# A change to a kernel

A Trainium2 kernel in Tile for eight cores. Each change is traced through the code before it is run; then its result is given, and at the end why.

## The inputs

From the reference program:

~~~python
D_MODEL = 1024
BATCH = 1
SEQ = 512
DEPTH = 2
N_META = 16
CHUNK = 128
PAD = CHUNK - N_META
EPS = 1e-6
SSD_HEADS = 16
SSD_HEAD_DIM = 64
SSD_D_INNER = SSD_HEADS * SSD_HEAD_DIM
SSD_GROUPS = 2
SSD_HEADS_PER_GROUP = SSD_HEADS // SSD_GROUPS
SSD_STATE = 128
SSD_CONV = 4
SSD_CONV_CH = SSD_D_INNER + 2 * SSD_GROUPS * SSD_STATE
MLA_HEADS = 16
MLA_NOPE = 64
MLA_ROPE = 32
MLA_V = 64
MLA_Q_RANK = 384
MLA_KV_RANK = 256
ROPE_BASE = 10000.0
IN_SPLITS = (SSD_D_INNER, SSD_CONV_CH, SSD_HEADS, MLA_Q_RANK, MLA_KV_RANK, MLA_ROPE)
D_IN = sum(IN_SPLITS)
AB_WIDTH = SSD_D_INNER + MLA_HEADS * MLA_V
LRU_WIDTH = 1280
LRU_BLOCKS = 10
LRU_BLOCK = LRU_WIDTH // LRU_BLOCKS
LRU_CONV = 4
LRU_C = 8.0
D_FF = 4 * D_MODEL
N_EVEN = (DEPTH + 1) // 2
N_ODD = DEPTH // 2
kernel_name = 'hybrid_ssd_mla_rglru_sandwich_meta'
~~~

The reference program's inputs, by name, type and shape, before any split over the cores:

~~~text
x: bfloat16 [1, 512, 1024]
meta_tokens: bfloat16 [16, 1024]
mix_pre_g: bfloat16 [2, 1024]
mix_post_g: bfloat16 [2, 1024]
mlp_pre_g: bfloat16 [2, 1024]
mlp_post_g: bfloat16 [2, 1024]
w_up: bfloat16 [2, 1024, 4096]
w_down: bfloat16 [2, 4096, 1024]
w_in: bfloat16 [1, 1024, 3248]
ssd_conv_w: bfloat16 [1, 4, 1536]
ssd_conv_b: bfloat16 [1, 1536]
ssd_dt_bias: bfloat16 [1, 16]
ssd_a_log: bfloat16 [1, 16]
ssd_d: bfloat16 [1, 16]
ssd_norm_g: bfloat16 [1, 1024]
mla_q_norm_g: bfloat16 [1, 384]
mla_w_q_up: bfloat16 [1, 384, 1536]
mla_kv_norm_g: bfloat16 [1, 256]
mla_w_kv_up: bfloat16 [1, 256, 2048]
w_out_ab: bfloat16 [1, 2048, 1024]
rg_w_x: bfloat16 [1, 1024, 1280]
rg_w_y: bfloat16 [1, 1024, 1280]
rg_conv_w: bfloat16 [1, 4, 1280]
rg_conv_b: bfloat16 [1, 1280]
rg_w_a: bfloat16 [1, 10, 128, 128]
rg_b_a: bfloat16 [1, 1280]
rg_w_i: bfloat16 [1, 10, 128, 128]
rg_b_i: bfloat16 [1, 1280]
rg_lambda: bfloat16 [1, 1280]
rg_w_out: bfloat16 [1, 1280, 1024]
~~~

## The kernel

This version passes the check below. Parts that the changes do not touch are left out, as marked.

~~~python
import numpy as np
import ml_dtypes
from concourse import mybir
import concourse.bass as bass
F32 = mybir.dt.float32
BF = mybir.dt.bfloat16
AF = mybir.ActivationFunctionType
ALU = mybir.AluOpType
AX = mybir.AxisListType
G8 = [list(range(8))]
EPS = 1e-6
ALL = ("core_a", "core_b", "hbm")
NEG = -1e30
def input_shard_spec():
    return {
        "w_up": (None, None, ALL),
        "w_down": (None, ALL, None),
        "mla_w_q_up": (None, None, ALL),
        "mla_w_kv_up": (None, None, ALL),
        "ssd_norm_g": (None, ALL),
        "ssd_dt_bias": (None, ALL),
        "ssd_a_log": (None, ALL),
        "ssd_d": (None, ALL),
    }
# ... lines 25 to 36 left out
        sg = -1.0 if j < 16 else 1.0
# ... lines 38 to 81 left out
def kernel(tc, ins, outs):
# ... lines 83 to 92 left out
    TE, V, S, GP, SY = nc.tensor, nc.vector, nc.scalar, nc.gpsimd, nc.sync
    NT = [272, 256]
    NN = [34, 32]
    BASE = [0, 272]
    CH = [[(0, 16), (16, 128), (144, 128)], [(0, 128), (128, 128)]]
    from contextlib import ExitStack
    with ExitStack() as es:
        wp = es.enter_context(tc.sbuf_pool(name="wp", bufs=1))
        xp = es.enter_context(tc.sbuf_pool(name="xp", bufs=1))
        kp = es.enter_context(tc.sbuf_pool(name="kp", bufs=2))
        pp = es.enter_context(tc.psum_pool(name="pp", bufs=1))
        banks = [pp.tile([128, 512], F32, name=f"bk{i}", bufs=1) for i in range(8)]
        slots = {"mm": [banks[i][:, :] for i in range(6)],
                 "ss": [banks[7][:, 128 * i:128 * i + 128] for i in range(4)]}
# ... lines 107 to 109 left out
        def ps(tag, dt=F32):
            fr = slot_free[tag]
            i = min((f, i) for i, f in enumerate(fr) if f is not None)[1]
            fr[i] = None
            t = slots[tag][i]
            t = t.bitcast(BF) if dt == BF else t[:, :]
            owner_of[id(t)] = (tag, i, t)
            return t
        def free(t):
            tag, i, _ = owner_of.pop(id(t))
            slot_free[tag][i] = now[0]
        def slot_time(tag):
            return min((f for f in slot_free[tag] if f is not None), default=None)
        T = {}
        HOP = 0.15
        LAT = {"P": 0.2, "A": 0.17, "V": 0.15, "G": 0.6}
        def rq(eng):
            def f(dur, *deps, ps=None, st=None):
                return (eng, dur, deps, ps, st)
            return f
        rP, rA, rV, rG = rq("P"), rq("A"), rq("V"), rq("G")
        def key(k):
            return ("K", k)
        efree = {"P": 0.0, "A": 0.0, "V": 0.0, "G": 0.0}
        actset = ["natural_log_exp_and_others"]
        LNEXP = "natural_log_exp_and_others"
        GELU = "gelu_apprx_tanh_and_others"
        tasks = []
        def spawn(gen, prio=0.0):
            t = {"g": gen, "prio": prio, "req": None}
            tasks.append(t)
            advance(t, None)
        def advance(t, val):
            try:
                t["req"] = t["g"].send(val)
            except StopIteration:
                t["req"] = None
                tasks.remove(t)
        def warm(gap):
            n = int(WARM * gap / 0.066)
            for _ in range(n // 4):
                TE.matmul(banks[6][:, :], lhsT=junk[:, 0:128], rhs=junk[:], start=True, stop=True)
            for _ in range(n % 4):
                TE.matmul(banks[6][:, 0:128], lhsT=junk[:, 0:128], rhs=junk[:, 0:128], start=True, stop=True)
        WARM = 0.9
# ... lines 155 to 194 left out
        def rcopy(dv, da, *deps):
            return rV(dv, *deps) if max((efree["V"],) + deps) + dv <= max((efree["A"],) + deps) + da else rA(da, *deps)
        def do_copy(rqst, dst, src):
            if rqst[0] == "V":
                return V.tensor_copy(dst, src)
            return act(dst, src, AF.Identity)
        SILU = "silu_and_others"
# ... lines 202 to 204 left out
        xr = xp.tile([82, 1024], BF, name="xr", tag="fo")
        x = ins["x"]
        offA = nc.s_assert_within(SY.snap(34 * pid - 16 * ((pid + 7) // 8)), 0, 222, skip_runtime_bounds_check_because="34*pid-16 for pid>0, 0 for pid 0")
        sel = wp.tile([82, 66], BF, name="sel")
        P0 = wp.tile([16, 128], BF, name="P0")
        P1 = wp.tile([114, 128], BF, name="P1")
        P2 = wp.tile([80, 128], BF, name="P2")
        cb = wp.tile([128, 7 * 128], BF, name="cb")
        psel = wp.tile([128, 88], BF, name="psel")
        sp2 = wp.tile([2, 3], BF, name="sp2")
        sm = wp.tile([2, 388], F32, name="sm")
        cf = wp.tile([128, 384], F32, name="cf")
# ... lines 217 to 235 left out
        ones_t = wp.tile([128, 128], BF, name="ones")
        V.memset(ones_t[:], 1.0)
        ones = ones_t[:]
        junk = wp.tile([128, 512], BF, name="junk")
        V.memset(junk[:], 0.0)
        nones_t = wp.tile([128, 128], BF, name="nones")
# ... lines 242 to 254 left out
        def wload(o, i, depth=2):
# ... lines 256 to 262 left out
            if after is not None:
                tc.add_manual_dep(d.ins, after.ins.name,
# ... lines 265 to 267 left out
        def kload(name, cols, w=128, tag=None):
            t = wp.tile([128, 8, w], BF, name=name, tag=tag or name)
            wload(t[:], win[0, :, cols].rearrange("(k p) f -> p k f", p=128), 6)
            return t
# ... lines 272 to 275 left out
        w_B = wp.tile([128, 8, 128], BF, name="w_B", tag="win1")
        w_C = wp.tile([128, 8, 128], BF, name="w_C", tag="win2")
        w_xs = wp.tile([128, 8, 128], BF, name="w_xs", tag="win0")
        w_z = wp.tile([128, 8, 128], BF, name="w_z", tag="win3")
        qraw = wp.tile([128, 3, 192], BF, name="qraw")
        kvraw = wp.tile([128, 2, 2, 128], BF, name="kvraw")
        tq = wp.tile([128, 528], F32, name="tq")
        kct = wp.tile([128, 2, 528], F32, name="kct")
        V.memset(kct[0:96], 0.0)
        wo = wp.tile([128, 2, 1024], BF, name="wo")
        wm = [wp.tile([128, 8192], BF, name=f"wm{l}", tag=f"wm{l}") for l in range(2)]
        wup = [w[:, 0:4096].rearrange("p (k f) -> p k f", k=8) for w in wm]
        wdn = [w[:, 4096:8192].rearrange("p (k f) -> p k f", k=4) for w in wm]
        rga = wp.tile([128, 2, 128], BF, name="rga")
        rgi = wp.tile([128, 2, 128], BF, name="rgi")
        rgo = wp.tile([128, 2, 1024], BF, name="rgo")
        rgx, rgy = [], []
        coff = {k: SY.snap(v) for k, v in dict(B=2048 + grp, C=2304 + grp, xs=1024 + p128, wo1=1024 + p128, blk=8 + pid % 2).items()}
        def win_load(t, cols):
            wload(t[:], win[0, :, cols].rearrange("(k p) f -> p k f", p=128), 4)
        def load_mlp(l):
            us = ins["w_up"][l].rearrange("(k p) f -> p k f", p=128)
            ds_ = ins["w_down"][l].rearrange("(k p) f -> p k f", p=128)
            for k in range(0, 8, 4):
                wload(wup[l][:, k:k + 4], us[:, k:k + 4])
            for k in range(0, 4, 2):
                wload(wdn[l][:, k:k + 2], ds_[:, k:k + 2])
        def first_loads():
            win_load(w_B, bass.ds(coff["B"], 128))
            win_load(w_C, bass.ds(coff["C"], 128))
        def second_loads():
# ... lines 307 to 316 left out
            SY.dma_start(out=P2[0:40, :], in_=rgp)
            for j, nm in enumerate(("rg_conv_b", "rg_b_a", "rg_b_i", "rg_lambda")):
                SY.dma_start(out=P2[40 + 10 * j:50 + 10 * j, :], in_=ins[nm].rearrange("l (a p) -> (l a) p", p=128))
        def rg_loads():
            blkid = (pid, coff["blk"])
            for b in range(2):
                rgx.append(wp.tile([128, 8, 128], BF, name=f"rgx{b}", tag=f"win{b}"))
                rgy.append(wp.tile([128, 8, 128], BF, name=f"rgy{b}", tag=f"win{2 + b}"))
            for b, off in enumerate((p128, blk2)):
                wload(rgx[b][:], ins["rg_w_x"][0, :, bass.ds(off, 128)].rearrange("(k p) f -> p k f", p=128))
                wload(rgy[b][:], ins["rg_w_y"][0, :, bass.ds(off, 128)].rearrange("(k p) f -> p k f", p=128))
                wload(rga[:, b, :], ins["rg_w_a"][0, bass.ds(blkid[b], 1), :, :].rearrange("o p f -> (o p) f"))
                wload(rgi[:, b, :], ins["rg_w_i"][0, bass.ds(blkid[b], 1), :, :].rearrange("o p f -> (o p) f"))
                wload(rgo[:, b, :], ins["rg_w_out"][0, bass.ds(off, 128), :])
            load_mlp(1)
        def allgather(dst, src, stream, pattern="R p f -> S p R f"):
            with tc.collective(replica_groups=G8, shared_outs=[dst], sems=1, stream=stream) as cc:
                (recv,) = cc.sems
                inc = cc.remote_dma_broadcast_einops(dst, src, remote_sem=recv, repeat=pattern)
                cc.wait_inc(recv, inc, acquire=[dst])
        def reducescatter(dst, src, stream):
            with tc.collective(replica_groups=G8, shared_outs=[dst], shared_ins=[src], sems=1, stream=stream) as cc:
                (recv,) = cc.sems
                inc = cc.remote_dma_broadcast_einops(dst, src, remote_sem=recv, reduce="R p S f -> S p f", op=ALU.add)
                cc.wait_inc(recv, inc, acquire=[dst], acquire_for_writing=[src])
        cst = wp.tile([128, 4], F32, name="cst")
        V.memset(cst[:, 0:1], EPS)
        V.memset(cst[:, 1:2], float(-0.5 * np.log(96.0)))
        V.memset(cst[:, 2:3], float(np.log(0.5)))
        eps_c, lsc_c, lhalf_c = cst[:, 0:1], cst[:, 1:2], cst[:, 2:3]
        one2 = wp.tile([2, 128], F32, name="one2")
        V.memset(one2[:], 1.0)
        ones8 = wp.tile([8, 128], F32, name="ones8")
        V.memset(ones8[:], 1.0)
        hl = wp.tile([128, 2], F32, name="hl")
        V.memset(hl[:], 0.0)
        par0 = wp.tile([128, 16], F32, name="par0")
        par = wp.tile([128, 88], F32, name="par")
        wq = wp.tile([128, 3, 2, 128], BF, name="wq")
        wk = wp.tile([128, 2, 2, 128], BF, name="wk")
        V.memset(wk[:], 0.0)
        wv = wp.tile([128, 2, 2, 64], BF, name="wv")
        dg = wp.tile([128, 3, 4, 128], BF, name="dg")
        rdg = wp.tile([128, 2, 4, 128], BF, name="rdg")
        kT = wp.tile([128, 2, 528], BF, name="kT")
        VB = []
        for c in range(5):
            t = wp.tile([128, 256], BF, name=f"VB{c}")
# ... lines 365 to 367 left out
        for s in range(2):
            for c in range(len(CH[s])):
                t = wp.tile([128, 256], BF, name=f"xdtp{s}{c}")
                V.memset(t[:, 64:128], 0.0)
                xdtp[s].append(t)
        prevp = wp.tile([128, 256], BF, name="prevp")
        V.memset(prevp[:, 64:128], 0.0)
        prevf = wp.tile([128, 2, 64], F32, name="prevf")
        def heads(t, L):
            return t[0:L, :].rearrange("p (h f) -> p h f", h=2)[:, :, 0:64]
        def padded(t, L, h):
            return t[0:L, 64 * h:64 * h + 128]
        halo = [wp.tile([128, 3, 3 + NT[s]], BF, name=f"cv{s}") for s in range(2)]
        V.memset(halo[0][:, :, 0:3], 0.0)
        rhalo = [wp.tile([128, 2, 3 + NT[s]], BF, name=f"rcv{s}") for s in range(2)]
        V.memset(rhalo[0][:, :, 0:3], 0.0)
        s2f = wp.tile([2, 4], F32, name="s2f")
        ea2 = wp.tile([2, 4], F32, name="ea2")
        abc = wp.tile([128, 2], F32, name="abc")
        dcol = wp.tile([128, 1], F32, name="dcol")
        lamc = wp.tile([128, 6, 2], F32, name="lamc")
        cl = wp.tile([128, 2, 2], F32, name="cl")
        hb = wp.tile([128, 2, 2], F32, name="hb")
        hT = [wp.tile([128, 8, NN[s]], F32, name=f"hT{s}") for s in range(2)]
        GAIN = {"mix_pre_g": (par0, 0), "mix_post_g": (par, 0), "mlp_pre_g": (par, 16), "mlp_post_g": (par, 32)}
        def gain(k, layer, n):
            t, c = GAIN[k]
            c += 8 * layer
            return t[:, c:c + 8].unsqueeze(2).to_broadcast([128, 8, n])
        def cwc(i, t):
            c = 48 + 5 * i + t
            return par[:, c:c + 1]
        def cbc(i):
            return cwc(i, 4)
        ng_c = par[:, 63:64]
        qg_c = [par[:, 64 + k:65 + k] for k in range(3)]
        kg_c = [par[:, 67 + k:68 + k] for k in range(2)]
        def rgc(b, j):
            c = 72 + 8 * b + j
            return par[:, c:c + 1]
        ST = [dict(), dict()]
        def prep():
# ... lines 410 to 416 left out
            t = yield rP(0.2, 11.0, ps="mm")
            p = ps("mm")
            TE.matmul(p[:, 0:72], lhsT=P1[:], rhs=psel[0:114, 0:72], start=True, stop=True)
            t = yield rV(0.15, t)
            V.tensor_copy(par[:, 0:72], p[:, 0:72])
            free(p)
            T["par"] = t
            t1 = yield rV(0.1, 11.0)
            V.tensor_copy(s2f[:, 0:3], sp2[:])
            t2 = yield rA(0.2, t1, st=LNEXP)
            act(ea2[:, 0:1], s2f[:, 1:2], AF.Exp)
            t2 = yield rV(0.1, t2)
            V.tensor_scalar(ea2[:, 1:2], ea2[:, 0:1], -1.0, None, ALU.mult)
# ... lines 430 to 464 left out
        def prep_rg():
# ... lines 466 to 473 left out
            t = yield rV(0.1, t)
            V.tensor_copy(par[:, 72:88], p[:, 0:16])
            free(p)
            for b in range(2):
                for t_ in range(4):
                    yield rV(0.1, t)
                    V.tensor_scalar(rdg[:, b, t_], ident, rgc(b, t_), None, ALU.mult)
            for b in range(2):
                t1 = yield rV(0.1, t)
                V.tensor_copy(lamc[:, 0, b:b + 1], rgc(b, 7))
                t1 = yield rV(0.1, t)
                V.tensor_scalar(hb[:, 0, b:b + 1], rgc(b, 5), 0.5, None, ALU.mult)
                t1 = yield rV(0.1, t)
                V.tensor_scalar(hb[:, 1, b:b + 1], rgc(b, 6), 0.5, None, ALU.mult)
            t1 = yield rV(0.1, t1)
            V.tensor_scalar(lamc[:, 1], lamc[:, 0], -1.0, None, ALU.mult)
            t1 = yield rV(0.1, t1)
            V.tensor_tensor(lamc[:, 2], lamc[:, 0], lamc[:, 1], ALU.min)
            t1 = yield rA(0.2, t1, st=LNEXP)
            act(lamc[:, 3], lamc[:, 2], AF.Exp)
            t1 = yield rA(0.2, t1, st=LNEXP)
            act(lamc[:, 3], lamc[:, 3], AF.Ln, bias=1.0)
            t1 = yield rV(0.1, t1)
            V.scalar_tensor_tensor(lamc[:, 4], lamc[:, 1], 0.0, lamc[:, 3], ALU.max, ALU.add)
            t1 = yield rV(0.1, t1)
            V.tensor_scalar(cl[:, 0], lamc[:, 4], -8.0, None, ALU.mult)
            t1 = yield rV(0.1, t1)
            V.tensor_scalar(cl[:, 1], lamc[:, 4], -4.0, None, ALU.mult)
            T["rgp"] = t1
        def rms_g(src, s, t):
            n = NN[s]
            t = yield rA(0.3, t)
            sq = kp.tile([128, 8, 34], BF, name="osq", tag=f"osq{s}", bufs=1)
            act(sq[:, :, 0:n], src, AF.Square)
            t = yield rP(0.5, t, ps="mm")
            sp = ps("mm")
            for d in range(8):
                TE.matmul(sp[:, 0:n], lhsT=ones, rhs=sq[:, d, 0:n], start=(d == 0), stop=(d == 7))
            t = yield rA(0.2, t, st=LNEXP)
            ln = kp.tile([128, 34], F32, name="oln", tag=f"oln{s}", bufs=1)
            act(ln[:, 0:n], sp[:, 0:n], AF.Ln, scale=1.0 / 1024, bias=eps_c)
            free(sp)
            t = yield rA(0.2, t, st=LNEXP)
            r = kp.tile([128, 34], F32, name="or", tag=f"or{s}", bufs=1)
            act(r[:, 0:n], ln[:, 0:n], AF.Exp, scale=-0.5)
            return t, r[:, None, 0:n].to_broadcast([128, 8, n])
        evs = {}
        def send_norm(s, k, layer, t):
            n = NN[s]
            t1 = yield rV(0.35, t)
            hg = kp.tile([128, 8, 34], F32, name="ohg", tag=f"og{s}", bufs=1)
            V.tensor_tensor(hg[:, :, 0:n], hT[s][:], gain(k, layer, n), ALU.mult)
            t2, r = yield from rms_g(hT[s][:], s, t)
            t = yield rV(0.35, t1, t2)
            hn = xp.tile([128, 8, n], BF, name=f"hn{s}", tag=f"hn{s}", bufs=2)
# ... lines 529 to 532 left out
            if s == 1 and not T.get("started1"):
                T["started1"] = 0.0
                t1 = yield key("lat0s")
                t = max(t, t1)
            t = yield rG(2.0, t)
            ev = xp.tile([128, 8, 8, n], BF, name=f"ev{s}", tag=f"ev{s}", bufs=1)
            allgather(ev[:].rearrange("p r a b -> p r (a b)"), hn[:].rearrange("p a b -> p (a b)"), f"m{s}")
            evs[s] = ev
            return t
        def owner(s, msend, post, layer, t):
            n = NN[s]
            t = yield rG(3.3, t)
            mr = xp.tile([128, 8, n], BF, name=f"mr{s}", tag=f"mr{s}", bufs=2)
            reducescatter(mr[:].rearrange("p a b -> p (a b)"), msend[:].rearrange("p r a b -> p r (a b)"), f"m{s}")
            t1 = yield rV(0.3, t)
            mg = kp.tile([128, 8, 34], F32, name="omg", tag=f"og{s}", bufs=1)
            V.tensor_tensor(mg[:, :, 0:n], mr[:], gain(post, layer, n), ALU.mult)
            t2, r = yield from rms_g(mr[:], s, t)
            t = yield rV(0.35, t1, t2)
            V.tensor_tensor(mg[:, :, 0:n], mg[:, :, 0:n], r, ALU.mult)
            t = yield rV(0.35, t)
            V.tensor_tensor(hT[s][:], hT[s][:], mg[:, :, 0:n], ALU.add)
            return t
        def init(s):
            n = NN[s]
# ... lines 558 to 568 left out
        def proj(s, w, ev, p):
            for k in range(8):
                TE.matmul(p[:, 0:NT[s]], lhsT=w[:, k, :], rhs=ev[:, :, k, :], start=(k == 0), stop=(k == 7))
        PJ = 1.2
        def lat_task(s, t_ev):
# ... lines 574 to 579 left out
            lsend = xp.tile([128, N], BF, name=f"ls{s}")
# ... lines 581 to 585 left out
            lat = xp.tile([128, 8, N], BF, name=f"lat{s}", tag=f"lat{s}")
# ... lines 587 to 592 left out
        def dt_task(s, t_ev):
# ... lines 594 to 600 left out
            rw = xp.tile([2, N], F32, name=f"rw{s}")
# ... lines 602 to 605 left out
            xp_ = ps("ss")
            for ci, (o, L) in enumerate(CH[s]):
                TE.matmul(xp_[:, 2 * ci:2 * ci + 2], lhsT=rw[:, o:o + 128], rhs=I2, start=True, stop=True)
            w = 2 * nch
            d = wp.tile([128, 6, 6], F32, name=f"dts{s}")
# ... lines 611 to 613 left out
            t = yield rV(0.08, t)
            V.scalar_tensor_tensor(d[:, 1, 0:w], d[:, 0, 0:w], -1.0, d[:, 0, 0:w], ALU.mult, ALU.min)
            t = yield rA(0.2, t, st=LNEXP)
            act(d[:, 1, 0:w], d[:, 1, 0:w], AF.Exp)
            t = yield rA(0.2, t, st=LNEXP)
            act(d[:, 1, 0:w], d[:, 1, 0:w], AF.Ln, bias=1.0)
            t = yield rV(0.08, t)
            V.scalar_tensor_tensor(d[:, 0, 0:w], d[:, 0, 0:w], 0.0, d[:, 1, 0:w], ALU.max, ALU.add)
            t1 = yield rV(0.08, t)
            V.tensor_tensor(d[:, 2, 0:w].rearrange("p (c h) -> p c h", h=2), d[:, 0, 0:w].rearrange("p (c h) -> p c h", h=2),
                            abc[:, None, :].to_broadcast([128, nch, 2]), ALU.mult)
            t2 = yield rV(0.08, t)
            V.tensor_scalar(d[:, 1, 0:w], d[:, 0, 0:w], 1e-30, None, ALU.max)
            t2 = yield rA(0.2, t2, st=LNEXP)
            act(d[:, 1, 0:w], d[:, 1, 0:w], AF.Ln)
            t3 = yield rP(0.25 * nch, t1, ps="ss")
            cs = ps("ss")
            for ci, (o, L) in enumerate(CH[s]):
                r_ = d[0:L, 2, 2 * ci:2 * ci + 2]
                for j, m in enumerate((triF, triS, onesF)):
                    TE.matmul(cs[:, 6 * j + 2 * ci:6 * j + 2 * ci + 2], lhsT=m[0:L, :], rhs=r_, start=True, stop=True)
            t4 = yield rV(0.08, t3, t2)
            V.tensor_tensor(d[:, 3, 0:w], d[:, 1, 0:w], cs[:, 0:w], ALU.subtract)
            t5 = yield rA(0.2, t3, st=LNEXP)
            act(d[:, 4:6, 0:w], cs[:, 6:18].rearrange("p (a b) -> p a b", a=2)[:, :, 0:w], AF.Exp)
            free(cs)
            t5 = yield rV(0.08, t5)
# ... lines 641 to 645 left out
            for ci, (o, L) in enumerate(CH[s]):
# ... lines 647 to 649 left out
                for h in range(2):
                    l_ = d[0:L, 2, 2 * ci + h:2 * ci + h + 1].to_broadcast([L, 128])
                    TE.matmul(pv[:, h, 0:L], lhsT=l_, rhs=triF[0:L, 0:L], start=(h == 0), stop=True, skip_group_check=True)
                te = yield rA(0.3, t, st=LNEXP)
                ea = kp.tile([128, 2, 128], BF, name="ea", tag=f"ea{s}{ci}", bufs=1)
                act(ea[:, :, 0:L], pv[:, :, 0:L], AF.Exp)
                t = yield rP(0.2, te)
                for h in range(2):
                    TE.matmul(pv[0:L, h, 0:L], lhsT=ident[0:L, 0:L], rhs=mask_kq[0:L, 0:L], start=False, stop=True, skip_group_check=True)
                dec = kp.tile([128, 2, 128], BF, name="dec", tag=f"dec{s}{ci}", bufs=1)
                for h in range(2):
                    td_ = yield rA(0.22, t, t4, st=LNEXP)
                    act(dec[0:L, h, 0:L], pv[0:L, h, 0:L], AF.Exp, bias=d[0:L, 3, 2 * ci + h:2 * ci + h + 1])
                free(p)
                decs.append((ea, dec, te, td_))
                T[f"dec{s}{ci}"] = max(te, td_)
        def z_task(s, t_ev):
            st, ev, N = ST[s], evs[s], NT[s]
            t = yield rP(PJ, t_ev, ps="mm")
            p = ps("mm")
            proj(s, w_z, ev, p)
            st["silu_in"][3] = p
            T[f"si{s}3"] = t
        def conv_task(s, t_ev, i, j, w):
            st, ev, N = ST[s], evs[s], NT[s]
            t = yield rP(PJ, t_ev, ps="mm")
            p = ps("mm")
            proj(s, w, ev, p)
            if s == 1:
                yield key(f"halo{i}")
            q = rcopy(0.38, 0.3, t)
            t = yield q
            do_copy(q, halo[s][:, i, 3:3 + N], p[:, 0:N])
            free(p)
            if s == 0:
                T[f"halo{i}"] = t
            else:
                t = yield rV(0.1, t)
                V.tensor_copy(halo[1][:, i, 0:3], halo[0][:, i, NT[0]:NT[0] + 3])
            tdg = yield key("dg")
            t = yield rP(0.55, t, tdg, ps="mm")
            p = ps("mm")
            for k in range(4):
                TE.matmul(p[:, 0:N], lhsT=dg[:, i, k], rhs=halo[s][:, i, k:k + N], start=(k == 0), stop=(k == 3))
            st["silu_in"][i] = p
            T[f"si{s}{i}"] = t
        def silu_task(s):
            st, N = ST[s], NT[s]
            t = 0.0
            for i in range(4):
                t1 = yield key(f"si{s}{i}")
                t = max(t, t1)
            zs = xp.tile([128, N], BF, name=f"zs{s}")
            st["zs"] = zs
            for i in (1, 2, 0, 3):
                t1 = yield rA(0.3, t, st=SILU)
                p = st["silu_in"][i]
                if i == 3:
                    act(zs[:], p[:, 0:N], AF.Silu)
                    T[f"zs{s}"] = t1
                else:
                    act(st["xbc"][:, i], p[:, 0:N], AF.Silu, bias=cbc(i))
                    T[f"xbc{s}{i}"] = t1
                free(p)
        def mix0(s, t_ev):
            st, N = ST[s], NT[s]
            st["xbc"] = xp.tile([128, 3, N], BF, name=f"xbc{s}")
            pr = 0.3 * s
            spawn(lat_task(s, t_ev), pr)
            spawn(dt_task(s, t_ev), pr + 0.02)
            spawn(conv_task(s, t_ev, 1, 0, w_B), pr + 0.04)
            spawn(conv_task(s, t_ev, 2, 1, w_C), pr + 0.05)
            spawn(conv_task(s, t_ev, 0, 2, w_xs), pr + 0.06)
            spawn(z_task(s, t_ev), pr + 0.08)
            st["silu_in"] = {}
            spawn(silu_task(s), pr)
            spawn(ssd(s), pr)
            t1 = yield key(f"ssd{s}")
            t3 = yield key(f"wry{s}")
            t = yield rV(0.3, t1, t3)
            gT = xp.tile([128, N], BF, name=f"gT{s}")
            V.scalar_tensor_tensor(gT[:], st["y2"][:], ng_c, st["wry"][:, 0:N], ALU.mult, ALU.mult)
            t2 = yield key(f"mla{s}0")
            t4 = yield key(f"mla{s}1")
            ms, t = yield from out_proj(s, [wo[:, 0, :], wo[:, 1, :]], [gT[:], st["oT"][:]], t, max(t2, t4))
            return ms, t
        def ssd(s):
            st, N = ST[s], NT[s]
            tB = yield key(f"xbc{s}1")
            tC = yield key(f"xbc{s}2")
            tX = yield key(f"xbc{s}0")
            td = yield key(f"dts{s}")
            tB = max(tB, tC)
            xbc, d = st["xbc"], st["d"]
            xs, Bm, Cm = xbc[:, 0], xbc[:, 1], xbc[:, 2]
            y1 = xp.tile([128, N], BF, name=f"y1{s}")
            for ci, (o, L) in enumerate(CH[s]):
# ... lines 747 to 763 left out
                if not last:
                    xw = kp.tile([128, 2, 64], BF, name="xw", tag=f"xw{s}", bufs=2)
# ... lines 766 to 768 left out
                if not last:
                    bt = kp.tile([128, 128], BF, name="bt", tag=f"bt{s}", bufs=2)
# ... lines 771 to 779 left out
                M = kp.tile([128, 2, 128], BF, name="M", tag=f"M{s}", bufs=2)
# ... lines 781 to 784 left out
                if not first:
                    C2 = kp.tile([128, 2, 128], BF, name="C2", tag=f"C2{s}", bufs=2)
# ... lines 787 to 819 left out
            y2 = xp.tile([128, N], BF, name=f"y2{s}")
            V.tensor_tensor(y2[:], y1[:], st["zs"][:], ALU.mult)
            t = yield rA(0.3, t)
            sq = kp.tile([128, 272], BF, name="ysq", tag=f"ysq{s}", bufs=1)
# ... lines 824 to 829 left out
            srow = xp.tile([1, N], F32, name=f"srow{s}")
# ... lines 831 to 833 left out
            s8 = xp.tile([8, N], F32, name=f"s8{s}")
# ... lines 835 to 844 left out
        def rstd_wide(s, src_ps, N, scale, bias, tag, t):
            t = yield rA(0.3, t, st=LNEXP)
            ln = kp.tile([128, 272], F32, name="wln", tag=f"wln{s}{tag}", bufs=1)
            act(ln[:, 0:N], src_ps, AF.Ln, scale=scale, bias=eps_c)
            t = yield rA(0.3, t, st=LNEXP)
            r = ln
            if bias is None:
                act(r[:, 0:N], ln[:, 0:N], AF.Exp, scale=-0.5)
            else:
                act(r[:, 0:N], ln[:, 0:N], AF.Exp, scale=-0.5, bias=bias)
            return t, r
        def mla_k(s, t0, t, sq):
# ... lines 857 to 864 left out
            kvn = kp.tile([128, 2, 272], BF, name="kvn", tag=f"kvn{s}", bufs=1)
            V.tensor_tensor(kvn[:, :, 0:N], lat[:, 3:5, :], rk[:, None, 0:N].to_broadcast([128, 2, N]), ALU.mult)
            tkr = yield rV(0.6, t0)
            krc = kp.tile([128, 2, 272], BF, name="krc", tag=f"krc{s}", bufs=1)
# ... lines 869 to 896 left out
        def mla_q(s, t0, t, sq):
# ... lines 898 to 905 left out
            T2 = kp.tile([128, 272], F32, name="T2", tag=f"T2{s}", bufs=1)
            V.tensor_tensor(T2[:, 0:N], rq_[:, 0:N], tq[:, g0:g0 + N], ALU.mult)
            tw = yield key("wqk")
            qT = xp.tile([128, 2, N], BF, name=f"qT{s}", tag=f"qT{s}")
# ... lines 910 to 919 left out
        def mla(s, t0):
            st, N, g0 = ST[s], NT[s], BASE[s]
            lat = st["lat"]
            sq = kp.tile([128, 5, 272], BF, name="lsq", tag=f"lsq{s}", bufs=1)
# ... lines 924 to 927 left out
            st["oT"] = xp.tile([128, N], BF, name=f"oT{s}")
            st["ld"] = kp.tile([128, 272], F32, name="ld", tag=f"ld{s}", bufs=1)
# ... lines 930 to 934 left out
        def mla_max(s, h, tqk, Ds):
            N, g0, qT = NT[s], BASE[s], ST[s]["qT"]
            for ci, (o, L) in enumerate(CH[s]):
# ... lines 938 to 948 left out
                mx = kp.tile([128, 2], F32, name="mx", tag=f"mx{s}{h}", bufs=2)
# ... lines 950 to 956 left out
                D = kp.tile([128, 128], BF, name="D", tag=f"D{s}{h}", bufs=3 - s)
# ... lines 958 to 971 left out
        def mla_head(s, h):
# ... lines 973 to 978 left out
            KB = [(0, 16), (16, 128), (144, 128)] + ([(272, 128), (400, 128)] if s else [])
# ... lines 980 to 989 left out
            for kb in range(len(KB) + 1):
                if kb < len(KB):
                    ko, KL = KB[kb]
                    lo = max(0, ko - g0)
                    cs = [(ci, o, L) for ci, (o, L) in enumerate(CH[s]) if o >= lo]
                    t = yield rP(0.15 + 0.1 + 0.1 * len(cs), tqk, tD, ps="mm")
                    p = ps("mm")
                    TE.matmul(p[0:KL, lo:N], lhsT=kT[:, h, ko:ko + KL], rhs=qT[:, h, lo:N], start=True, stop=False)
                    if ko >= g0:
                        TE.matmul(p[0:KL, lo:lo + KL], lhsT=ident[0:KL, 0:KL], rhs=mask_kq[0:KL, 0:KL], start=False, stop=False)
                    for j, (ci, o, L) in enumerate(cs):
                        TE.matmul(p[0:KL, o:o + L], lhsT=nones[0:L, 0:KL], rhs=Ds[ci][0:L, 0:L], start=False, stop=(j == len(cs) - 1))
                    t = yield rA(0.3, t, st=LNEXP)
                    pT = kp.tile([128, 272], BF, name="pT", tag=f"pT{s}{h}", bufs=2)
                    act(pT[0:KL, lo:N], p[0:KL, lo:N], AF.Exp)
                    free(p)
                if pend is not None:
                    pkb, ppT, pt = pend
                    ko, KL = KB[pkb]
                    lo = max(0, ko - g0)
                    tl = yield rP(0.15, pt, tv, ps="mm" if po is None else None)
                    if po is None:
                        po = ps("mm")
                    TE.matmul(po[:, lo:N], lhsT=padded(VB[pkb], KL, h), rhs=ppT[0:KL, lo:N], start=(pkb == 0), stop=(pkb == len(KB) - 1))
                if kb < len(KB):
                    pend = (kb, pT, t)
            a, b = (0, 64) if h == 0 else (64, 0)
            ld = st["ld"]
            t = yield rA(0.3, tl, st=LNEXP)
            act(ld[a:a + 64, 0:N], po[b:b + 64, 0:N], AF.Ln)
            t = yield rA(0.3, t, st=LNEXP)
            act(ld[a:a + 64, 0:N], ld[a:a + 64, 0:N], AF.Exp, scale=-1.0)
            t = yield rV(0.4, t)
            V.tensor_tensor(oT[a:a + 64, :], po[a:a + 64, 0:N], ld[a:a + 64, 0:N], ALU.mult)
# ... lines 1024 to 1026 left out
        def out_proj(s, lhs_list, rhs_list, t, t2=0.0):
            N, n = NT[s], NN[s]
            ms = xp.tile([128, 8, 8, n], BF, name=f"ms{s}", tag=f"ms{s}", bufs=1)
            K = len(lhs_list)
            te = 0.0
            for d in range(8):
                tp = yield rP(0.137 * K, t, t2, ps="mm")
                p = ps("mm")
                for k in range(K):
                    TE.matmul(p[:, 0:N], lhsT=lhs_list[k][:, d * 128:(d + 1) * 128], rhs=rhs_list[k], start=(k == 0), stop=(k == K - 1))
                src = p[:, 0:N].rearrange("p (r j) -> p r j", r=8)
                q = rcopy(0.38, 0.3, tp)
                te = max(te, (yield q))
                do_copy(q, ms[:, :, d, :], src)
                free(p)
            return ms, te
        def mlp(s, l, t_ev):
            N, ev = NT[s], evs[s]
            u = xp.tile([128, 4, N], BF, name=f"u{s}", tag=f"u{s}")
            tu = 0.0
            for f in range(4):
                t = yield rP(PJ, t_ev, ps="mm")
                p = ps("mm")
                for k in range(8):
                    TE.matmul(p[:, 0:N], lhsT=wup[l][:, k, f * 128:(f + 1) * 128], rhs=ev[:, :, k, :], start=(k == 0), stop=(k == 7))
                t = yield rA(0.32, t)
                rl = kp.tile([128, 272], F32, name="rl", tag=f"rl{s}", bufs=2)
                act(rl[:, 0:N], p[:, 0:N], AF.Relu)
                free(p)
                tu = yield rV(0.35, t)
                V.tensor_tensor(u[:, f], rl[:, 0:N], rl[:, 0:N], ALU.mult)
            return (yield from out_proj(s, [wdn[l][:, k, :] for k in range(4)], [u[:, k] for k in range(4)], tu))
        def rgx_task(s, t_ev, b):
            st, N, ev = ST[s], NT[s], evs[s]
            xrt, tr, ti = st["xrt"], st["tr"], st["ti"]
            t = yield rP(PJ, t_ev, ps="mm")
            p = ps("mm")
            proj(s, rgx[b], ev, p)
            if s == 1:
                yield key(f"rh{b}")
            t = yield rV(0.4, t)
            V.tensor_copy(rhalo[s][:, b, 3:3 + N], p[:, 0:N])
            free(p)
            if s == 1:
                t = yield rV(0.1, t)
                V.tensor_copy(rhalo[1][:, b, 0:3], rhalo[0][:, b, NT[0]:NT[0] + 3])
            else:
                T[f"rh{b}"] = t
            trg = yield key("rgp")
            t = yield rP(0.55, t, trg, ps="mm")
            p = ps("mm")
            for k in range(4):
                TE.matmul(p[:, 0:N], lhsT=rdg[:, b, k], rhs=rhalo[s][:, b, k:k + N], start=(k == 0), stop=(k == 3))
            tx = yield rV(0.4, t)
            V.tensor_scalar(xrt[:, b], p[:, 0:N], rgc(b, 4), None, ALU.add)
            free(p)
            for k, (w, dst) in enumerate(((rga, tr), (rgi, ti))):
                t = yield rP(0.15, tx, ps="mm")
                p = ps("mm")
                TE.matmul(p[:, 0:N], lhsT=w[:, b, :], rhs=xrt[:, b], start=True, stop=True)
                t = yield rA(0.37, t, st=GELU)
                act(dst[:, b], p[:, 0:N], AF.Tanh, scale=0.5, bias=hb[:, k, b:b + 1])
                free(p)
            T[f"gx{s}{b}"] = t
        def rgy_task(s, t_ev, b):
            st, N, ev = ST[s], NT[s], evs[s]
            t = yield rP(PJ, t_ev, ps="mm")
            p = ps("mm")
            proj(s, rgy[b], ev, p)
            t = yield rA(0.3, t, st=GELU)
            act(st["gy"][:, b], p[:, 0:N], AF.Gelu_apprx_tanh)
            free(p)
            T[f"gyp{s}{b}"] = t
        def mix1(s, t_ev):
            st, N, ev = ST[s], NT[s], evs[s]
            st["xrt"] = xrt = xp.tile([128, 2, N], BF, name=f"xrt{s}", tag=f"y1{s}x")
            st["gy"] = gy = xp.tile([128, 2, N], BF, name=f"gy{s}", tag=f"gy{s}")
            st["tr"] = tr = xp.tile([128, 2, N], F32, name=f"tr{s}", tag=f"bcs{s}")
            st["ti"] = ti = xp.tile([128, 2, N], F32, name=f"ti{s}", tag=f"lat{s}")
            pr = 0.1 * s
            for b in range(2):
                spawn(rgx_task(s, t_ev, b), pr)
            for b in range(2):
                spawn(rgy_task(s, t_ev, b), pr + 0.3)
            tg = max((yield key(f"gx{s}0")), (yield key(f"gx{s}1")))
            ty = max((yield key(f"gyp{s}0")), (yield key(f"gyp{s}1")))
            tu = yield rV(0.65, tg)
            uu = xp.tile([128, 2, 272], F32, name="uu", tag=f"u{s}")
            V.scalar_tensor_tensor(uu[:, :, 0:N], ti[:], 1.0, xrt[:], ALU.add, ALU.mult)
            aa = xp.tile([128, 2, 272], F32, name="aa", tag=f"sg{s}2")
            e2 = (kp if s == 0 else wp).tile([128, 2, 272], F32, name="e2", tag="lsq0" if s == 0 else "kct", bufs=1)
            for b in range(2):
                t = yield rA(0.3, tg, st=LNEXP)
                act(e2[:, b, 0:N], tr[:, b], AF.Exp, scale=cl[:, 0, b:b + 1], bias=cl[:, 0, b:b + 1])
            t = yield rV(0.5, t)
            V.tensor_scalar(e2[:, :, 0:N], e2[:, :, 0:N], float(np.float32(1.0 - 2.0 ** -24)), None, ALU.min)
            for b in range(2):
                ta = yield rA(0.3, tg, st=LNEXP)
                act(aa[:, b, 0:N], tr[:, b], AF.Exp, scale=cl[:, 1, b:b + 1], bias=cl[:, 1, b:b + 1])
            t = yield rA(0.5, t, st=LNEXP)
            act(e2[:, :, 0:N], e2[:, :, 0:N], AF.Ln, scale=-1.0, bias=1.0)
            t = yield rA(0.5, t, st=LNEXP)
            act(e2[:, :, 0:N], e2[:, :, 0:N], AF.Exp, scale=0.5, bias=lhalf_c)
            t = yield rV(0.65, t, tu)
            V.tensor_tensor(uu[:, :, 0:N], uu[:, :, 0:N], e2[:, :, 0:N], ALU.mult)
            go = xp.tile([128, 2, N], BF, name=f"go{s}", tag=f"qT{s}")
            if s == 1:
                tA = yield key("hl0")
                t = max(t, tA)
            tgo = 0.0
            for b in range(2):
                t1 = yield rV(0.6, t, ta)
                hs = e2
                V.tensor_tensor_scan(hs[:, b, 0:N], aa[:, b, 0:N], uu[:, b, 0:N], hl[:, b:b + 1], ALU.mult, ALU.add)
                if s == 0:
                    t2 = yield rV(0.1, t1)
                    V.tensor_copy(hl[:, b:b + 1], hs[:, b, N - 1:N])
                    T["hl0b"] = t2
                tgo = yield rV(0.35, t1, ty)
                V.scalar_tensor_tensor(go[:, b], hs[:, b, 0:N], 1.0 if b == 0 else 0.25, gy[:, b], ALU.mult, ALU.mult)
            if s == 0:
                T["hl0"] = t2
            return (yield from out_proj(s, [rgo[:, 0, :], rgo[:, 1, :]], [go[:, 0], go[:, 1]], tgo))
        def final(s, t):
            n = NN[s]
            t = yield rV(0.35, t)
            hb16 = xp.tile([128, 8, n], BF, name=f"fh{s}", tag=f"hn{s}", bufs=2)
# ... lines 1154 to 1159 left out
            fo = xp.tile([n, 1024], BF, name=f"fo{s}", tag=f"u{s}")
# ... lines 1161 to 1163 left out
            fa = wp.tile([n, 8, 1024], BF, name=f"fa{s}", tag="wm0")
            allgather(fa[:], fo[:], f"m{s}")
            if s == 0:
                SY.dma_start(out=out[0, 0:18, :], in_=fa[16:34, 0, :])
                SY.dma_start(out=out[0, 18:256, :].rearrange("(r p) f -> p r f", p=34), in_=fa[:, 1:8, :])
            else:
                SY.dma_start(out=out[0, 256:512, :].rearrange("(r p) f -> p r f", p=32), in_=fa[:])
        def main(s):
            t = yield from init(s)
            if s == 1:
                T["rgprep"] = 0.0
            ms, t = yield from mix0(s, t)
            t = yield from owner(s, ms, "mix_post_g", 0, t)
            t = yield from send_norm(s, "mlp_pre_g", 0, t)
            ms, t = yield from mlp(s, 0, t)
            t = yield from owner(s, ms, "mlp_post_g", 0, t)
            t = yield from send_norm(s, "mix_pre_g", 1, t)
            ms, t = yield from mix1(s, t)
            t = yield from owner(s, ms, "mix_post_g", 1, t)
            t = yield from send_norm(s, "mlp_pre_g", 1, t)
            ms, t = yield from mlp(s, 1, t)
            t = yield from owner(s, ms, "mlp_post_g", 1, t)
            yield from final(s, t)
        ET = mybir.EngineType
        with tc.manual_schedule(engines={ET.PE, ET.Activation, ET.DVE}):
# ... lines 1189 to 1194 left out
~~~

## The check

Each version is built for the chip and then run in the instruction-level simulator with its race detector on. The run must end, and the outputs must be finite and agree with the reference within bounds. A version can fail by a data race, a semaphore race, a deadlock, NaN or inf, wrong values, a read of memory that it has not written, or a refusal by the build. The simulator fills memory that was never written with NaN and refuses most reads of bytes that still belong to an earlier tile. Tile gives a tile its slot at its first write; tiles of one tag take their slots in the order in which the code first writes them, while other ready work may be reordered; a deadlock over slots is found when the kernel is built. The race detector takes semaphore waits and drains, with what follows from them, as order. Queue order serves between TensorE's matmuls and transposes, except in the row-tile case below; on another engine it does not order a compute instruction's write after an earlier compute instruction's read, whatever the distance. It also counts as data races, when nothing orders them, two engines on one PSUM bank and 32-partition quadrant, reads included; two matmuls from different row tiles of one tiling mode into one bank and quadrant; and two Pool instructions in which different Q7 cores both read or both write the same 16 partitions, the cores being counted from each operand's start partition. A wait on an engine's compute instruction covers its earlier compute instructions. Most reads of SBUF or PSUM bytes last written under another tensor's name are refused, padding included.

## Change 1, to the kernel above

~~~diff
--- before.py
+++ after.py
@@ -342,8 +342,7 @@
         cst = wp.tile([128, 4], F32, name="cst")
         V.memset(cst[:, 0:1], EPS)
         V.memset(cst[:, 1:2], float(-0.5 * np.log(96.0)))
-        V.memset(cst[:, 2:3], float(np.log(0.5)))
-        eps_c, lsc_c, lhalf_c = cst[:, 0:1], cst[:, 1:2], cst[:, 2:3]
+        eps_c, lsc_c = cst[:, 0:1], cst[:, 1:2]
         one2 = wp.tile([2, 128], F32, name="one2")
         V.memset(one2[:], 1.0)
         ones8 = wp.tile([8, 128], F32, name="ones8")
@@ -352,6 +351,7 @@
         V.memset(hl[:], 0.0)
         par0 = wp.tile([128, 16], F32, name="par0")
         par = wp.tile([128, 88], F32, name="par")
+        ncb = wp.tile([128, 3], F32, name="ncb")
         wq = wp.tile([128, 3, 2, 128], BF, name="wq")
         wk = wp.tile([128, 2, 2, 128], BF, name="wk")
         V.memset(wk[:], 0.0)
@@ -420,6 +420,8 @@
             t = yield rV(0.15, t)
             V.tensor_copy(par[:, 0:72], p[:, 0:72])
             free(p)
+            t = yield rV(0.1, t)
+            V.tensor_scalar(ncb[:], par[:, 52:67].rearrange("p (a b) -> p a b", b=5)[:, :, 0], -1.0, None, ALU.mult)
             T["par"] = t
             t1 = yield rV(0.1, 11.0)
             V.tensor_copy(s2f[:, 0:3], sp2[:])
@@ -482,9 +484,9 @@
                 t1 = yield rV(0.1, t)
                 V.tensor_copy(lamc[:, 0, b:b + 1], rgc(b, 7))
                 t1 = yield rV(0.1, t)
-                V.tensor_scalar(hb[:, 0, b:b + 1], rgc(b, 5), 0.5, None, ALU.mult)
+                V.tensor_scalar(hb[:, 0, b:b + 1], rgc(b, 5), -1.0, None, ALU.mult)
                 t1 = yield rV(0.1, t)
-                V.tensor_scalar(hb[:, 1, b:b + 1], rgc(b, 6), 0.5, None, ALU.mult)
+                V.tensor_scalar(hb[:, 1, b:b + 1], rgc(b, 6), -1.0, None, ALU.mult)
             t1 = yield rV(0.1, t1)
             V.tensor_scalar(lamc[:, 1], lamc[:, 0], -1.0, None, ALU.mult)
             t1 = yield rV(0.1, t1)
@@ -496,9 +498,9 @@
             t1 = yield rV(0.1, t1)
             V.scalar_tensor_tensor(lamc[:, 4], lamc[:, 1], 0.0, lamc[:, 3], ALU.max, ALU.add)
             t1 = yield rV(0.1, t1)
-            V.tensor_scalar(cl[:, 0], lamc[:, 4], -8.0, None, ALU.mult)
+            V.tensor_scalar(cl[:, 0], lamc[:, 4], -16.0, None, ALU.mult)
             t1 = yield rV(0.1, t1)
-            V.tensor_scalar(cl[:, 1], lamc[:, 4], -4.0, None, ALU.mult)
+            V.tensor_scalar(cl[:, 1], lamc[:, 4], -8.0, None, ALU.mult)
             T["rgp"] = t1
         def rms_g(src, s, t):
             n = NN[s]
@@ -663,13 +665,32 @@
                 free(p)
                 decs.append((ea, dec, te, td_))
                 T[f"dec{s}{ci}"] = max(te, td_)
+        def sig_tail(e, n, t):
+            t = yield rV(0.06 + n / 1900.0, t)
+            V.tensor_scalar(e, e, 1e18, None, ALU.min)
+            t = yield rA(0.2 + n / 1400.0, t)
+            act(e, e, AF.Ln, bias=1.0)
+            t = yield rA(0.2 + n / 1400.0, t)
+            act(e, e, AF.Exp, scale=-1.0)
+            return t
+        def sigmoid(s, i, src, n, t, nbias, scale=-1.0):
+            t = yield rA(0.37, t)
+            e = kp.tile([128, 272], F32, name="se", tag=f"se{s}{i}", bufs=1)
+            act(e[:, 0:n], src, AF.Exp, scale=scale, bias=nbias)
+            t = yield from sig_tail(e[:, 0:n], n, t)
+            return t, e[:, 0:n]
         def z_task(s, t_ev):
             st, ev, N = ST[s], evs[s], NT[s]
             t = yield rP(PJ, t_ev, ps="mm")
             p = ps("mm")
             proj(s, w_z, ev, p)
-            st["silu_in"][3] = p
-            T[f"si{s}3"] = t
+            zs = xp.tile([128, N], BF, name=f"zs{s}")
+            st["zs"] = zs
+            t, sg = yield from sigmoid(s, 3, p[:, 0:N], N, t, 0.0)
+            t = yield rV(0.38, t)
+            V.tensor_tensor(zs[:], p[:, 0:N], sg, ALU.mult)
+            free(p)
+            T[f"zs{s}"] = t
         def conv_task(s, t_ev, i, j, w):
             st, ev, N = ST[s], evs[s], NT[s]
             t = yield rP(PJ, t_ev, ps="mm")
@@ -691,26 +712,11 @@
             p = ps("mm")
             for k in range(4):
                 TE.matmul(p[:, 0:N], lhsT=dg[:, i, k], rhs=halo[s][:, i, k:k + N], start=(k == 0), stop=(k == 3))
-            st["silu_in"][i] = p
-            T[f"si{s}{i}"] = t
-        def silu_task(s):
-            st, N = ST[s], NT[s]
-            t = 0.0
-            for i in range(4):
-                t1 = yield key(f"si{s}{i}")
-                t = max(t, t1)
-            zs = xp.tile([128, N], BF, name=f"zs{s}")
-            st["zs"] = zs
-            for i in (1, 2, 0, 3):
-                t1 = yield rA(0.3, t, st=SILU)
-                p = st["silu_in"][i]
-                if i == 3:
-                    act(zs[:], p[:, 0:N], AF.Silu)
-                    T[f"zs{s}"] = t1
-                else:
-                    act(st["xbc"][:, i], p[:, 0:N], AF.Silu, bias=cbc(i))
-                    T[f"xbc{s}{i}"] = t1
-                free(p)
+            t, sg = yield from sigmoid(s, i, p[:, 0:N], N, t, ncb[:, i:i + 1])
+            t = yield rV(0.38, t)
+            V.scalar_tensor_tensor(st["xbc"][:, i], p[:, 0:N], cbc(i), sg, ALU.add, ALU.mult)
+            free(p)
+            T[f"xbc{s}{i}"] = t
         def mix0(s, t_ev):
             st, N = ST[s], NT[s]
             st["xbc"] = xp.tile([128, 3, N], BF, name=f"xbc{s}")
@@ -721,8 +727,6 @@
             spawn(conv_task(s, t_ev, 2, 1, w_C), pr + 0.05)
             spawn(conv_task(s, t_ev, 0, 2, w_xs), pr + 0.06)
             spawn(z_task(s, t_ev), pr + 0.08)
-            st["silu_in"] = {}
-            spawn(silu_task(s), pr)
             spawn(ssd(s), pr)
             t1 = yield key(f"ssd{s}")
             t3 = yield key(f"wry{s}")
@@ -1050,7 +1054,7 @@
                 for k in range(8):
                     TE.matmul(p[:, 0:N], lhsT=wup[l][:, k, f * 128:(f + 1) * 128], rhs=ev[:, :, k, :], start=(k == 0), stop=(k == 7))
                 t = yield rA(0.32, t)
-                rl = kp.tile([128, 272], F32, name="rl", tag=f"rl{s}", bufs=2)
+                rl = kp.tile([128, 272], F32, name="rl", tag=f"se{s}{f % 2}", bufs=1)
                 act(rl[:, 0:N], p[:, 0:N], AF.Relu)
                 free(p)
                 tu = yield rV(0.35, t)
@@ -1058,7 +1062,7 @@
             return (yield from out_proj(s, [wdn[l][:, k, :] for k in range(4)], [u[:, k] for k in range(4)], tu))
         def rgx_task(s, t_ev, b):
             st, N, ev = ST[s], NT[s], evs[s]
-            xrt, tr, ti = st["xrt"], st["tr"], st["ti"]
+            xrt, gt = st["xrt"], st["gt"]
             t = yield rP(PJ, t_ev, ps="mm")
             p = ps("mm")
             proj(s, rgx[b], ev, p)
@@ -1080,29 +1084,35 @@
             tx = yield rV(0.4, t)
             V.tensor_scalar(xrt[:, b], p[:, 0:N], rgc(b, 4), None, ALU.add)
             free(p)
-            for k, (w, dst) in enumerate(((rga, tr), (rgi, ti))):
+            for k, w in enumerate((rga, rgi)):
                 t = yield rP(0.15, tx, ps="mm")
                 p = ps("mm")
                 TE.matmul(p[:, 0:N], lhsT=w[:, b, :], rhs=xrt[:, b], start=True, stop=True)
-                t = yield rA(0.37, t, st=GELU)
-                act(dst[:, b], p[:, 0:N], AF.Tanh, scale=0.5, bias=hb[:, k, b:b + 1])
+                t = yield rA(0.37, t)
+                act(gt[:, b, k], p[:, 0:N], AF.Exp, scale=-1.0, bias=hb[:, k, b:b + 1])
                 free(p)
+            t = yield from sig_tail(gt[:, b], 2 * N, t)
             T[f"gx{s}{b}"] = t
         def rgy_task(s, t_ev, b):
             st, N, ev = ST[s], NT[s], evs[s]
             t = yield rP(PJ, t_ev, ps="mm")
             p = ps("mm")
             proj(s, rgy[b], ev, p)
-            t = yield rA(0.3, t, st=GELU)
-            act(st["gy"][:, b], p[:, 0:N], AF.Gelu_apprx_tanh)
+            t1 = yield rA(0.37, t)
+            e = kp.tile([128, 272], F32, name="gw", tag=f"se{s}{2 + b}", bufs=1)
+            act(e[:, 0:N], p[:, 0:N], AF.Square)
+            t1 = yield rV(0.38, t1)
+            V.scalar_tensor_tensor(e[:, 0:N], e[:, 0:N], float(1.0 / 0.044715), p[:, 0:N], ALU.add, ALU.mult)
+            t1, sg = yield from sigmoid(s, b, e[:, 0:N], N, t1, 0.0, float(-2.0 * np.sqrt(2.0 / np.pi) * 0.044715))
+            t = yield rV(0.38, t1)
+            V.tensor_tensor(st["gy"][:, b], p[:, 0:N], sg, ALU.mult)
             free(p)
             T[f"gyp{s}{b}"] = t
         def mix1(s, t_ev):
             st, N, ev = ST[s], NT[s], evs[s]
             st["xrt"] = xrt = xp.tile([128, 2, N], BF, name=f"xrt{s}", tag=f"y1{s}x")
             st["gy"] = gy = xp.tile([128, 2, N], BF, name=f"gy{s}", tag=f"gy{s}")
-            st["tr"] = tr = xp.tile([128, 2, N], F32, name=f"tr{s}", tag=f"bcs{s}")
-            st["ti"] = ti = xp.tile([128, 2, N], F32, name=f"ti{s}", tag=f"lat{s}")
+            st["gt"] = gt = xp.tile([128, 2, 2, N], F32, name=f"gt{s}", tag=f"lat{s}")
             pr = 0.1 * s
             for b in range(2):
                 spawn(rgx_task(s, t_ev, b), pr)
@@ -1112,21 +1122,21 @@
             ty = max((yield key(f"gyp{s}0")), (yield key(f"gyp{s}1")))
             tu = yield rV(0.65, tg)
             uu = xp.tile([128, 2, 272], F32, name="uu", tag=f"u{s}")
-            V.scalar_tensor_tensor(uu[:, :, 0:N], ti[:], 1.0, xrt[:], ALU.add, ALU.mult)
+            V.tensor_tensor(uu[:, :, 0:N], gt[:, :, 1], xrt[:], ALU.mult)
             aa = xp.tile([128, 2, 272], F32, name="aa", tag=f"sg{s}2")
             e2 = (kp if s == 0 else wp).tile([128, 2, 272], F32, name="e2", tag="lsq0" if s == 0 else "kct", bufs=1)
             for b in range(2):
                 t = yield rA(0.3, tg, st=LNEXP)
-                act(e2[:, b, 0:N], tr[:, b], AF.Exp, scale=cl[:, 0, b:b + 1], bias=cl[:, 0, b:b + 1])
+                act(e2[:, b, 0:N], gt[:, b, 0], AF.Exp, scale=cl[:, 0, b:b + 1])
             t = yield rV(0.5, t)
             V.tensor_scalar(e2[:, :, 0:N], e2[:, :, 0:N], float(np.float32(1.0 - 2.0 ** -24)), None, ALU.min)
             for b in range(2):
                 ta = yield rA(0.3, tg, st=LNEXP)
-                act(aa[:, b, 0:N], tr[:, b], AF.Exp, scale=cl[:, 1, b:b + 1], bias=cl[:, 1, b:b + 1])
+                act(aa[:, b, 0:N], gt[:, b, 0], AF.Exp, scale=cl[:, 1, b:b + 1])
             t = yield rA(0.5, t, st=LNEXP)
             act(e2[:, :, 0:N], e2[:, :, 0:N], AF.Ln, scale=-1.0, bias=1.0)
             t = yield rA(0.5, t, st=LNEXP)
-            act(e2[:, :, 0:N], e2[:, :, 0:N], AF.Exp, scale=0.5, bias=lhalf_c)
+            act(e2[:, :, 0:N], e2[:, :, 0:N], AF.Exp, scale=0.5)
             t = yield rV(0.65, t, tu)
             V.tensor_tensor(uu[:, :, 0:N], uu[:, :, 0:N], e2[:, :, 0:N], ALU.mult)
             go = xp.tile([128, 2, N], BF, name=f"go{s}", tag=f"qT{s}")
~~~

### Trace

1. Hunks in order.
 - `lhalf_c` and its memset into `cst[:, 2:3]` go.
 - New `ncb` [128,3] F32 in `wp`.
 - `prep` writes `ncb` from `par` before `T["par"]`.
 - `hb` factors go from 0.5 to -1.0.
 - `cl` factors go from -8/-4 to -16/-8.
 - New `sig_tail` and `sigmoid` use `kp` tags `se{s}{i}`, F32 [128,272], bufs=1. `z_task` and `conv_task` use them, and `silu_task` with keys `si…` and dict `silu_in` goes.
 - `rl` moves from tag `rl{s}` (bufs 2) to `se{s}{f % 2}`.
 - `tr` (tag `bcs{s}`) and `ti` (tag `lat{s}`) become one `gt` [128,2,2,N] F32 under `lat{s}`. Tanh becomes Exp plus `sig_tail`.
 - `rgy_task` builds gelu from Square, a vector op and `sigmoid`.
 - `mix1` reads `gt` and drops its biases.

2. `ncb` columns. `par[:, 52:67]` has 15 columns, split a=3, b=5, with index 0 taken: columns 52, 57, 62. `cbc(i)` is `48 + 5*i + 4`, giving 52, 57, 62 for i = 0, 1, 2. These match, and all lie below column 72, so `V.tensor_copy(par[:, 0:72], …)` writes them just before. The operand is an SBUF view with element steps in the free dimension, starting at partition 0.

3. Is `ncb` written before its first read? The reader is `sigmoid(..., ncb[:, i:i + 1])` in `conv_task`, after `yield key("dg")`. `dg` is built in unprinted lines; the printed fact is that `dg` holds per-tap weights and the taps are `cwc` columns of `par`. `T["par"] = t` now follows the `ncb` write, so a task keyed on `par` comes after it. If instead `dg` is built later in `prep` itself, it follows in generator order. Both printed possibilities put the write first, and Tile then makes the semaphore from V to ACT.

4. Sigmoid arithmetic. `Exp(scale=-1.0, bias=-b)` is exp(-(p+b)). `min(e, 1e18)`, then `Ln` with bias 1.0, then `Exp(scale=-1.0)` give 1/(1+e). For conv, `(p + cbc(i)) * sg` is silu(p+b). For z the bias is 0.0 and `p * sg` is silu(p). At e = 1e18 the result is about 1e-18, so the tail is finite. An infinite e needs an argument beyond roughly 88.

5. Operand rules. `V.scalar_tensor_tensor(xbc, p, cbc(i), sg, …)` has one PSUM tensor (`p`), an SBUF scalar and an SBUF tensor. `V.tensor_tensor(zs, p, sg)` has one PSUM input. In `rgy_task`, `V.scalar_tensor_tensor(e, e, c, p, …)` also has one. The Trainium skill permits at most one PSUM tensor input on VectorE, so the second-reads-zeros case does not arise. All start at partition 0, so the quadrant hazard has no pair. Float biases 0.0 and 1.0: 1.0 is already used by `dt_task`; 0.0 is passed through `act`, whose body is not printed, and is the neutral value of the plain calls such as `act(sq…, AF.Square)`.

6. PSUM bank sharing between ACT and V. In `rgy_task` the readers of `p` are ACT Square, V stt (reads the `e` that Square wrote), then V `tensor_tensor` (reads `sg`, which ACT made from V's `e`). Each pair is chained by data. In z and conv, ACT Exp precedes V's product through `sg`. `free(p)` comes after the last read in each, so the slot's next matmul is emitted later and depends on that read. No unordered pair appears.

7. PSUM slot starvation. Before, four banks of six were held per half until `silu_task` had all four keys. Now each task frees `p` after its own ACT/V chain, and no key wait lies between taking `p` and freeing it in the added code. In `conv_task` and `rgx_task` the only key wait while holding is the old `halo{i}` or `rh{b}` one for s=1, which s=0 satisfies. s=1 holds at most three banks there, so s=0 still finds slots.

8. Removed waits. `silu_task` set `st["zs"]` and keys `zs`, `xbc`. `z_task` now sets `st["zs"]` and `T[f"zs{s}"]`, and conv sets `T[f"xbc{s}{i}"]`, each after the write is emitted. Could `ssd` reach `st["zs"][:]` before `z_task` creates it? The `zs` wait is in unprinted lines of `ssd`; the old code emitted the `zs` activation after the three `xbc` ones that release `ssd`, and it published `T[f"zs{s}"]` for a consumer. No printed line drops that consumer, so no failure follows here.

9. Slot order under `se{s}{i}`, bufs=1. For s=0, tag `se00`:
 - conv i=0 writes by Exp, last read by V stt;
 - mlp layer 0, f=0: Relu, V square; then f=2: Relu, V square;
 - `rgy_task` b=0: `sigmoid` Exp, then V product;
 - mlp layer 1, f=0 and f=2.
 `se02` is conv i=2, then `gw` of b=0; `se03` is z, then `gw` of b=1. Does any new first write get emitted before the old tile's last read? In mlp, V's multiply for f precedes the Relu of f+1 inside one generator. `mlp` follows `mix0`, which waits on `ssd` and so on all conv tasks. z's product could only lag if `ssd` did not wait for `zs`, but `y2` reads `zs`. `mix1` waits on both `gyp` keys before returning. No cycle forms.

10. `gt` under `lat{s}`. Bytes per partition at s=0: 2*2*272*4 = 4352; `lat` is 8*272*2 = 4352. At s=1 both are 4096. The slot does not grow. Its first write is the gate Exp in layer 1, after `out_proj` of layer 0 consumed `oT`, so the MLA reads of `lat` are already emitted. Every element is written: b, k in {0,1} each give N columns, before `sig_tail(gt[:, b], 2 * N, t)`.

11. Gate arithmetic. Old: exp(-4·sp·tanh - 4·sp), equal to exp(-8·sp·σ). New: scale `cl[:, 1]` = -8·sp on σ. Squared: -16·sp. `hb` = -bias with scale -1 gives σ(p+b). Old `uu` was 2σ·xrt, offset by log 0.5; new `uu` is σ·xrt with no bias. `k=0` is `rga`, read as `gt[:, b, 0]`; `k=1` is `rgi`, read as `gt[:, :, 1]`. `lhalf_c` has no remaining printed use.

12. Gelu. `(x² + 1/0.044715)·x` times -2·√(2/π)·0.044715 is -2·√(2/π)·(x + 0.044715x³). With `bias` 0.0, σ of the positive argument times x is the tanh form of gelu. The 1.0/0.25 factors in `go` are untouched.

13. Activation tables. No printed request asks for SILU or GELU any more, and `actset` starts at `natural_log_exp_and_others`. The new Exp/Ln requests carry no `st`, so the scheduler sees no switch. The Trainium skill says that the set has both exp and ln and that the compiler places loads; correctness does not hang on `st`.

14. Space. `se`: 8 tags × 1088 = 8704 bytes; `rl` removed 2×2×1088 = 4352. Net growth is 4352, plus a small `ncb`, less whatever `bcs{s}` shrinks. The total cannot be formed, because several tiles are unprinted. The printed large ones are `wm` 32768, `ev` and `ms` about 17 KiB and `lat` 8448, to be held with all the rest under about 208 KiB; the rest is not added up here.

15. Weighing. No fault followed from the steps. The riskiest new access is `st["zs"]`, which moves from `silu_task` to `z_task`; `T[f"zs{s}"] = t` after the product covers it. Second is the single-buffer `se` sharing, closed by the generator order in step 9. The forecast is a pass, with the unseen `zs` wait and the space total as residual risks.

Verdict before the run: it passes the check (chance of passing: 87 in 100).

### Result

The version passed the check.

## Why change 1 passed

A near version deadlocked:

~~~text
concourse.bass_interp.DeadlockException: Deadlock detected!
Tile gw_1490 (needed by I-1491, InstActivation from kernel.py::1103) is waiting for a slot of tag 'gw0' of pool 'kp' (bufs=1); all of that tag's slots are held by gw_1485.
If the tiles on a line above must be live at the same time, raise bufs= for their tag or give some of them another tag.
Core 0, ins I-1493, InstActivation from kernel.py::516 deadlocked waiting for instruction I-1491, InstActivation from kernel.py::1103 to start in instruction I-1493
Core 0, ins I-1494, InstTensorScalarPtr from kernel.py::1105 deadlocked waiting for instruction I-1491, InstActivation from kernel.py::1103 to complete in instruction I-1494
[cut]
~~~

From that version to this one:

~~~diff
--- before.py
+++ after.py
@@ -674,7 +674,7 @@
             act(e, e, AF.Exp, scale=-1.0)
             return t
-        def sigmoid(s, src, n, t, nbias, scale=-1.0):
+        def sigmoid(s, i, src, n, t, nbias, scale=-1.0):
             t = yield rA(0.37, t)
-            e = kp.tile([128, 272], F32, name="rl", tag=f"rl{s}", bufs=2)
+            e = kp.tile([128, 272], F32, name="se", tag=f"se{s}{i}", bufs=1)
             act(e[:, 0:n], src, AF.Exp, scale=scale, bias=nbias)
             t = yield from sig_tail(e[:, 0:n], n, t)
@@ -687,5 +687,5 @@
             zs = xp.tile([128, N], BF, name=f"zs{s}")
             st["zs"] = zs
-            t, sg = yield from sigmoid(s, p[:, 0:N], N, t, 0.0)
+            t, sg = yield from sigmoid(s, 3, p[:, 0:N], N, t, 0.0)
             t = yield rV(0.38, t)
             V.tensor_tensor(zs[:], p[:, 0:N], sg, ALU.mult)
@@ -713,5 +713,5 @@
             for k in range(4):
                 TE.matmul(p[:, 0:N], lhsT=dg[:, i, k], rhs=halo[s][:, i, k:k + N], start=(k == 0), stop=(k == 3))
-            t, sg = yield from sigmoid(s, p[:, 0:N], N, t, ncb[:, i:i + 1])
+            t, sg = yield from sigmoid(s, i, p[:, 0:N], N, t, ncb[:, i:i + 1])
             t = yield rV(0.38, t)
             V.scalar_tensor_tensor(st["xbc"][:, i], p[:, 0:N], cbc(i), sg, ALU.add, ALU.mult)
@@ -1055,5 +1055,5 @@
                     TE.matmul(p[:, 0:N], lhsT=wup[l][:, k, f * 128:(f + 1) * 128], rhs=ev[:, :, k, :], start=(k == 0), stop=(k == 7))
                 t = yield rA(0.32, t)
-                rl = kp.tile([128, 272], F32, name="rl", tag=f"rl{s}", bufs=2)
+                rl = kp.tile([128, 272], F32, name="rl", tag=f"se{s}{f % 2}", bufs=1)
                 act(rl[:, 0:N], p[:, 0:N], AF.Relu)
                 free(p)
@@ -1100,9 +1100,9 @@
             proj(s, rgy[b], ev, p)
             t1 = yield rA(0.37, t)
-            e = kp.tile([128, 272], F32, name="gw", tag=f"gw{s}", bufs=1)
+            e = kp.tile([128, 272], F32, name="gw", tag=f"se{s}{2 + b}", bufs=1)
             act(e[:, 0:N], p[:, 0:N], AF.Square)
             t1 = yield rV(0.38, t1)
             V.scalar_tensor_tensor(e[:, 0:N], e[:, 0:N], float(1.0 / 0.044715), p[:, 0:N], ALU.add, ALU.mult)
-            t1, sg = yield from sigmoid(s, e[:, 0:N], N, t1, 0.0, float(-2.0 * np.sqrt(2.0 / np.pi) * 0.044715))
+            t1, sg = yield from sigmoid(s, b, e[:, 0:N], N, t1, 0.0, float(-2.0 * np.sqrt(2.0 / np.pi) * 0.044715))
             t = yield rV(0.38, t1)
             V.tensor_tensor(st["gy"][:, b], p[:, 0:N], sg, ALU.mult)
~~~

The change could most easily have broken in the scratch tiles that `rgy_task` holds across several yields. Its `gw` tile is first written by `act(e[:, 0:N], p[:, 0:N], AF.Square)` and last read by the first Exp inside `sigmoid`. Two such tasks, b = 0 and 1, run interleaved under `spawn`, so both Squares can be emitted before either Exp.

The near version gave both tiles the tag `gw{s}` with `bufs=1`. Its message says that `gw_1490` waits for a slot of `gw0`, "held by gw_1485". Likely the second task's Square stood on the in-order ACT queue ahead of the first task's Exp: the message has I-1493, from another line, waiting for I-1491 to start. The Exp that would release `gw_1485` then could not run.

This version tags the tile `se{s}{2 + b}` and the sigmoid's own tile `se{s}{b}`, so the four live tiles of one half have four tags. In `mix0` the four sigmoids use i = 0 to 3, also distinct. In `mlp` the two alternating tags are reused only after the square for that `f` has been emitted by the same generator.

The deciding rule, one slot for two live tiles on a fixed engine order, comes from the message and the code.

On a chip. No chip run of this version is shown, and a pass in the simulator leaves that open.

The trace in hindsight. Step 9 decided it, but only in part: it showed that tags reused between phases are released in generator order. It did not ask whether the two `rgy_task` generators, interleaved, hold tiles of one tag at once, which is the fault that the near version met; its own listing of `gw` under `se02` and `se03` holds the answer.

Step 8 is false in one part: `z_task` sets `st["zs"]` before `yield from sigmoid`, so before the product that writes `zs` is emitted; only `T[f"zs{s}"]` and the `xbc` keys follow their writes. Any wait on the `zs` key would lie in left-out lines, and the pass settles that doubt for the simulator. Step 3 calls it a printed fact that the taps in `dg` are `cwc` columns of `par`, but no printed line joins the two: `dg` is built in left-out lines. Step 14 rested on a total that could not be formed. The version passed with both. Recounted: columns 52, 57, 62; 4352 bytes for `gt`; 8 × 1088 = 8704 for `se`, net 4352. The run contradicts none of the other steps.

To carry over. When a change gives scratch tiles to generators that a scheduler interleaves on in-order engines, list for each tag which tiles can be live at once across the concurrent tasks, including a helper's own tile, and compare that with `bufs`.
